# A change to a kernel

A Trainium2 kernel in Tile. Each change is traced through the code before it is run; then its result is given, and at the end why.

## The inputs

From the reference program:

~~~python
D_MODEL = 1024
BATCH = 1
SEQ = 2048
DEPTH = 1
MEM_TOKENS = 256
ROPE_THETA = 10000.0
RMS_EPS = 1e-6
Q_BLOCK = 128
NEG_INF = -1e30
MLA_HEADS = 8
Q_LORA = 256
KV_LORA = 128
MLA_NOPE = 64
MLA_ROPE = 32
MLA_QK = MLA_NOPE + MLA_ROPE
MLA_V = 64
MLA_W = MLA_HEADS * MLA_V
DIFF_HEADS = 4
DIFF_D = 32
DIFF_V = 2 * DIFF_D
DIFF_W = DIFF_HEADS * DIFF_V
MEM_HEADS = 4
MEM_D = 64
MEM_W = MEM_HEADS * MEM_D
D_MIX = MLA_W + DIFF_W + MEM_W
IN_SPLITS = [
    Q_LORA,
    KV_LORA,
    MLA_ROPE,
    DIFF_HEADS * 2 * DIFF_D,
    DIFF_HEADS * 2 * DIFF_D,
    DIFF_W,
    MEM_W,
    D_MIX,
]
D_IN = int(sum(IN_SPLITS))
IN_OFFSETS = [int(v) for v in np.cumsum(IN_SPLITS)[:-1]]
kernel_name = "hymba_mla_diffattn_memory_block"
_drawn_inputs = setup_inputs
def setup_inputs(seed: int = 0) -> dict:
    key = jax.random.key(seed)
    ks = jax.random.split(key, 24)
    f32 = jnp.float32
    def nrm(k, shape, fan_in):
        return jax.random.normal(k, shape, f32) * (fan_in ** -0.5)
    def gain(k, shape):
        return 1.0 + 0.01 * jax.random.normal(k, shape, f32)
    x = jax.random.normal(ks[0], (BATCH, SEQ, D_MODEL), f32)
    mem = jax.random.normal(ks[1], (BATCH, MEM_TOKENS, D_MODEL), f32)
    offsets = jax.random.randint(ks[2], (BATCH, 1), 0, 4096, dtype=jnp.int32)
    positions = offsets + jnp.arange(SEQ, dtype=jnp.int32)[None, :]
    return {
        "x": x,
        "mem": mem,
        "positions": positions,
        "norm_g": gain(ks[3], (DEPTH, D_MODEL)),
        "w_in": nrm(ks[4], (DEPTH, D_MODEL, D_IN), D_MODEL),
        "mla_q_norm_g": gain(ks[5], (DEPTH, Q_LORA)),
        "mla_kv_norm_g": gain(ks[6], (DEPTH, KV_LORA)),
        "w_uq": nrm(ks[7], (DEPTH, Q_LORA, MLA_HEADS * MLA_QK), Q_LORA),
        "w_ukv": nrm(ks[8], (DEPTH, KV_LORA, MLA_HEADS * (MLA_NOPE + MLA_V)), KV_LORA),
        "mla_qn_g": gain(ks[9], (DEPTH, MLA_QK)),
        "mla_kn_g": gain(ks[10], (DEPTH, MLA_QK)),
        "diff_qn_g": gain(ks[11], (DEPTH, DIFF_D)),
        "diff_kn_g": gain(ks[12], (DEPTH, DIFF_D)),
        "diff_lambda": 0.1 * jax.random.normal(ks[13], (DEPTH, 4, DIFF_D), f32),
        "diff_subln_g": gain(ks[14], (DEPTH, DIFF_V)),
        "mem_norm_g": gain(ks[15], (DEPTH, D_MODEL)),
        "w_mem_kv": nrm(ks[16], (DEPTH, D_MODEL, 2 * MEM_W), D_MODEL),
        "mem_qn_g": gain(ks[17], (DEPTH, MEM_D)),
        "mem_kn_g": gain(ks[18], (DEPTH, MEM_D)),
        "w_out": nrm(ks[19], (DEPTH, D_MIX, D_MODEL), D_MIX),
    }
def setup_inputs(seed=0):
    import zlib
    import numpy as np
    out = dict(_drawn_inputs(seed))
    spreads = {}
    factors = {'norm_g': 8.0,
     'mla_q_norm_g': 8.0,
     'mla_kv_norm_g': 8.0,
     'mla_qn_g': 8.0,
     'mla_kn_g': 8.0,
     'diff_qn_g': 8.0,
     'diff_kn_g': 8.0,
     'diff_subln_g': 8.0,
     'mem_norm_g': 8.0,
     'mem_qn_g': 8.0,
     'mem_kn_g': 8.0}
    for name, (base, spread) in spreads.items():
        noise = np.random.default_rng([zlib.crc32(name.encode()), seed]).standard_normal(out[name].shape)
        drawn = base * np.exp(spread * noise) if base else spread * noise
        out[name] = __import__('jax').numpy.asarray(drawn.astype(out[name].dtype))
    for name, factor in factors.items():
        out[name] = (out[name] * factor).astype(out[name].dtype)
    return out
~~~

## The kernel

This version passes the check below. Parts that the changes do not touch are left out, as marked.

~~~python
import math
from contextlib import ExitStack
import numpy as np
import concourse.bass as bass
import concourse.tile as tile
from concourse import mybir
from concourse.masks import make_causal_mask, make_identity, make_lower_triangular
from concourse._compat import with_exitstack
F32 = mybir.dt.float32
F16 = mybir.dt.float16
BF16 = mybir.dt.bfloat16
I32 = mybir.dt.int32
AF = mybir.ActivationFunctionType
ALU = mybir.AluOpType
AX = mybir.AxisListType
P = 128
S = 2048
NT = S // P
NB = 4
DM = 1024
NK = DM // P
EPS = 1e-6
NEG = -1.0e30
WS = 64.0
MS = 32.0
LAM_INIT = 0.8 - 0.6 * math.exp(-0.3 * 0)
def _bc(ap, axis, n):
    ap = ap.unsqueeze(axis)
    shape = list(ap.shape)
    shape[axis] = n
    return ap.broadcast_to(shape)
@with_exitstack
def hybrid_block(ctx: ExitStack, tc: tile.TileContext, x, mem, positions, norm_g, w_in, mla_q_norm_g,
                 mla_kv_norm_g, w_uq, w_ukv, mla_qn_g, mla_kn_g, diff_qn_g, diff_kn_g, diff_lambda,
                 diff_subln_g, mem_norm_g, w_mem_kv, mem_qn_g, mem_kn_g, w_out, out):
    nc = tc.nc
    V, A, G, T, SP = nc.vector, nc.scalar, nc.gpsimd, nc.tensor, nc.sync
    cst = ctx.enter_context(tc.tile_pool(name="cst", bufs=1))
    big = ctx.enter_context(tc.tile_pool(name="big", bufs=22))
    kvp = ctx.enter_context(tc.tile_pool(name="kvp", bufs=5))
    wk = ctx.enter_context(tc.tile_pool(name="wk", bufs=1))
    sm = ctx.enter_context(tc.tile_pool(name="sm", bufs=2))
    dr = ctx.enter_context(tc.tile_pool(name="dr", bufs=1, space=bass.MemoryType.DRAM))
    ps_p = ctx.enter_context(tc.tile_pool(name="ps_p", bufs=2, space=bass.MemoryType.PSUM))
    ps_e = ctx.enter_context(tc.tile_pool(name="ps_e", bufs=3, space=bass.MemoryType.PSUM))
    ps_s = ctx.enter_context(tc.tile_pool(name="ps_s", bufs=2, space=bass.MemoryType.PSUM))
    ps_v = ctx.enter_context(tc.tile_pool(name="ps_v", bufs=1, space=bass.MemoryType.PSUM))
    def stack(shape, name):
        return wk.tile(shape, F16, tag="s2", name=name, bufs=6)
    def bigt(shape, name):
        return big.tile(shape, F16, tag="big", name=name)
    ident = cst.tile([P, P], BF16, name="ident")
    make_identity(nc, ident)
    mask_t = cst.tile([P, P], BF16, name="mask_t")
    make_lower_triangular(nc, mask_t, val=NEG, diag=False)
    mask_e = cst.tile([P, P], BF16, name="mask_e")
    make_causal_mask(nc, mask_e, mask_val=NEG)
    mhalf = cst.tile([P, 1], F32, name="mhalf")
    G.memset(mhalf, -0.5)
    halfpi = cst.tile([P, 1], F32, name="halfpi")
    G.memset(halfpi, math.pi / 2)
    def gain_cols(src, n, name, scale=None, eng=None):
        t = cst.tile([P, n], F32, name=name)
        (eng or SP).dma_start(t, src[0].rearrange("(k p) -> p k", p=P))
        if scale is not None:
            V.tensor_scalar_mul(t, t, scale)
        return t
    def gain_row(src, n, name):
        t = cst.tile([P, n], F32, name=name)
        SP.dma_start(t, src.broadcast_to([P, n]))
        return t
    gx = gain_cols(norm_g, NK, "gx", WS)
    gm = gain_cols(mem_norm_g, NK, "gm", WS, G)
    def rstd_of(ss, shape, name, tag="rstd", eps=EPS):
        r = sm.tile([P, 32 if tag == "rstd" else 8], F32, tag=tag, name=name)
        n = int(np.prod(shape))
        rv = r[:, 0:n]
        if len(shape) == 2:
            rv = rv.rearrange("p (a b) -> p a b", b=shape[1])
        G.tensor_scalar(rv, ss, eps, None, ALU.add)
        m = mhalf
        if len(shape) == 2:
            m = m.unsqueeze(2)
        G.tensor_tensor(rv, rv, m.broadcast_to([P] + list(shape)), ALU.pow)
        return rv
    def stage(name, pool=None):
        if pool is big:
            return big.tile([P, DM], F32, tag="big", name=name)
        if pool is kvp:
            return kvp.tile([P, DM], F32, tag="kT", name=name)
        return wk.tile([P, DM], F32, tag="f4", name=name, bufs=2)
    turned = []
    MPACE = 3
    PACE, NPACE = 6, 6
    def load(dst, src, pace=PACE):
        if 0 < len(turned) < 2 * NPACE:
            with tc.issue_after(turned[max(0, len(turned) - pace)].ins):
                SP.dma_start(dst, src)
        else:
            SP.dma_start(dst, src)
    def fetch_rows(src, name, pool=None, pace=PACE):
        xt = stage(f"xt_{name}", pool)
        load(xt, src, pace)
        return xt
    def turn(dst, src):
        for h in range(2):
            ps = ps_e.tile([P, 512], F32, tag="pe", name="pt")
            for k in range(4):
                T.matmul(ps[:, k * P:k * P + P], lhsT=src[:, (4 * h + k) * P:(4 * h + k + 1) * P], rhs=ident,
                         start=(k == 0), stop=(k == 3), skip_group_check=True)
            d = dst[:, 4 * h:4 * h + 4].rearrange("p k c -> p (k c)")
            last = V.tensor_copy(d, ps) if h else A.activation(d, ps, AF.Copy)
        return last
    def normed_t(xt, name, on_pe=False):
        hi = stack([P, DM], f"xh_{name}")
        ss = sm.tile([P, 1], F32, tag="ss1", name=f"ss_{name}")
        A.activation(hi, xt, AF.Square, scale=1.0 / math.sqrt(DM), accum_out=ss)
        r = rstd_of(ss, [1], f"r_{name}", "rstd_x")
        A.activation(hi, xt, AF.Copy, scale=r)
        ht = bigt([P, 2, NK, P], f"ht_{name}")
        turned.append(turn(ht[:, 0], hi) if on_pe else SP.dma_start_transpose(ht[:, 0], hi))
        lo = stack([P, DM], f"xl_{name}")
        V.scalar_tensor_tensor(lo, xt, r, hi, ALU.mult, ALU.subtract)
        turned.append(turn(ht[:, 1], lo) if on_pe else SP.dma_start_transpose(ht[:, 1], lo))
        return ht
    def load_w(w, cols, gains, name, out, pool=None, ahead=2, pace=PACE):
        n = sum(c for _, c in cols)
        kpu = 2 if n > 256 else 4
        def fetch(i):
            st = stage(f"wst_{name}{i}", pool).rearrange("p (k c) -> p k c", k=2)
            at = 0
            for c0, c in cols:
                load(st[:, :, at:at + c], w[0, 2 * i * P:(2 * i + 2) * P, c0:c0 + c].rearrange("(k p) c -> p k c", p=P), pace)
                at += c
            return st
        sts = [fetch(i) for i in range(ahead - 1)]
        yield 1.0
        for i in range(NK // 2):
            if i + ahead - 1 < NK // 2:
                sts.append(fetch(i + ahead - 1))
                yield 1.0
            st = sts[i]
            if 2 * i % kpu == 0:
                wt = bigt([P, kpu, 2, 1024 // kpu], f"w_{name}{i}")
            for k in range(2):
                g = gains[:, 2 * i + k:2 * i + k + 1]
                dst = wt[:, (2 * i + k) % kpu]
                A.activation(dst[:, 0, :n], st[:, k, :n], AF.Copy, scale=g)
                V.scalar_tensor_tensor(dst[:, 1, :n], st[:, k, :n], g, dst[:, 0, :n], ALU.mult, ALU.subtract)
                out.append(dst)
            yield 1.0
    def project(ps, ht, units, n):
        for k in range(NK):
            wt = units[k]
            T.matmul(ps[:, :n], lhsT=ht[:, 0, k], rhs=wt[:, 0, :n], start=(k == 0), stop=False)
            T.matmul(ps[:, :n], lhsT=ht[:, 0, k], rhs=wt[:, 1, :n], start=False, stop=False)
            T.matmul(ps[:, :n], lhsT=ht[:, 1, k], rhs=wt[:, 0, :n], start=False, stop=(k == NK - 1))
    def project_block(hts, units, n, dst):
        for t in range(4):
            ps = ps_p.tile([P, 512], F32, tag="pp", name="pp")
            project(ps, hts[t], units, n)
            A.activation(dst[:, t, 0:n], ps[:, :n], AF.Copy, scale=1.0 / WS)
            yield 0.01 * n
    def new_qkv(name):
        return wk.tile([P, 4, 256], F32, tag="qkv", name=name, bufs=2)
    def tmp4(name):
        return wk.tile([P, 1024], F32, tag="t4", name=name, bufs=2)
    top = tc.cur_priority
    tc.cur_priority = top + 1000
    g_mk = gain_row(mem_kn_g, 64, "g_mk")
    g_mq = gain_row(mem_qn_g, 64, "g_mq")
    V.tensor_tensor(g_mk, g_mk, g_mq, ALU.mult)
    mk = []
    mv = kvp.tile([P, 2, 4, 130], F16, tag="V", name="mv", bufs=5)
    mem_left = [0]
    def mem_kv():
        units = []
        xts = []
        for t in range(2):
            xts.append(fetch_rows(mem[0, t * P:(t + 1) * P, :], f"m{t}", big, MPACE))
            yield 1.0
        yield from load_w(w_mem_kv, [(0, 512)], gm, "mkv", units, kvp, pace=MPACE)
        hts = []
        for t in range(2):
            hts.append(normed_t(xts[t], f"m{t}"))
            yield 1.0
        kv = tmp4("mem_kv").rearrange("p (t c) -> p t c", t=2)
        for t in range(2):
            ps = ps_p.tile([P, 512], F32, tag="pp", name="pp")
            project(ps, hts[t], units, 512)
            A.activation(kv[:, t, :], ps, AF.Copy, scale=1.0 / WS)
            yield 5.0
        sq = tmp4("mem_sq")[:, 0:512].rearrange("p (t c) -> p t c", t=2)
        A.activation(sq, kv[:, 0:2, 0:256], AF.Square, scale=1.0 / 8.0)
        ss = sm.tile([P, 8], F32, tag="yss", name="mem_ss")
        V.reduce_sum(ss[:, 0:8], sq.rearrange("p t (h d) -> p (t h) d", d=64), axis=AX.X)
        r = rstd_of(ss[:, 0:8], [8], "mem_r", "rstd_x")
        kn = tmp4("mem_kn")[:, 0:512].rearrange("p (t h d) -> p t h d", t=2, d=64)
        rr = _bc(r.rearrange("p (t h) -> p t h", h=4), 3, 64)
        V.tensor_tensor(kn, kv[:, 0:2, 0:256].rearrange("p t (h d) -> p t h d", d=64), rr, ALU.mult)
        kn = kn.rearrange("p t h d -> p (t h) d")
        V.tensor_tensor(kn, kn, _bc(g_mk, 1, 8), ALU.mult)
        s1 = stack([P, 8, 2, 64], "mem_s1")
        s2 = stack([P, 8, 128], "mem_s2")
        A.activation(s1, _bc(kn, 2, 2), AF.Copy)
        V.tensor_tensor(s2[:, :, 0:64], kn, s1[:, :, 0, :], ALU.subtract)
        G.memset(s2[:, :, 64:128], MS)
        mk12 = kvp.tile([P, 2, 2, 4, P], F16, tag="kT", name="mk12")
        mk.extend([mk12[:, 0], mk12[:, 1]])
        SP.dma_start_transpose(mk[0].rearrange("p t h k -> p (t h) k"), s1.rearrange("p a b c -> p (a b c)"))
        SP.dma_start_transpose(mk[1].rearrange("p t h k -> p (t h) k"), s2.rearrange("p a c -> p (a c)"))
        vv = kv[:, 0:2, 256:512].rearrange("p t (h d) -> p t h d", d=64)
        A.activation(mv[:, :, :, 0:64], vv, AF.Copy)
        V.tensor_tensor(mv[:, :, :, 65:129], vv, mv[:, :, :, 0:64], ALU.subtract)
        G.memset(mv[:, :, :, 64:65], WS)
        mem_left.clear()
        yield 1.0
    cos_t = cst.tile([P, NT, 16], F32, name="cos_t")
    sin_t = cst.tile([P, NT, 16], F32, name="sin_t")
    def rope_tables():
        w1 = tmp4("rp1")
        w2 = tmp4("rp2")
        pos_i = w2[:, 768:784].bitcast(I32)
        SP.dma_start(pos_i, positions[0].rearrange("(t p) -> p t", p=P))
        pos_f = w2[:, 784:800]
        V.tensor_copy(pos_f, pos_i)
        inv = np.float32(10000.0) ** (-np.arange(0, 32, 2, dtype=np.float32) / np.float32(32))
        inv_t = w2[:, 800:816]
        for i in range(16):
            G.memset(inv_t[:, i:i + 1], float(inv[i]))
        ang = w1[:, 0:256]
        k = w1[:, 256:512]
        h = w1[:, 512:768]
        r = w1[:, 768:1024]
        a3 = ang.rearrange("p (t f) -> p t f", f=16)
        V.tensor_tensor(a3, _bc(pos_f, 2, 16), _bc(inv_t, 1, NT), ALU.mult)
        magic = 12582912.0
        V.tensor_scalar(k, ang, 1.0 / math.pi, magic, ALU.mult, ALU.add)
        V.tensor_scalar_sub(k, k, magic)
        p1 = 201.0 / 64.0
        p2 = math.pi - p1
        e2 = 2.0 ** (math.floor(math.log2(p2)) - 10)
        p2 = math.floor(p2 / e2) * e2
        p3 = math.pi - p1 - p2
        V.scalar_tensor_tensor(r, k, -p1, ang, ALU.mult, ALU.add)
        V.scalar_tensor_tensor(r, k, -p2, r, ALU.mult, ALU.add)
        V.scalar_tensor_tensor(r, k, -p3, r, ALU.mult, ALU.add)
        V.tensor_scalar(h, k, 0.5, -0.25, ALU.mult, ALU.add)
        V.tensor_scalar_add(h, h, magic)
        V.tensor_scalar_sub(h, h, magic)
        V.scalar_tensor_tensor(h, h, -2.0, k, ALU.mult, ALU.add)
        V.tensor_scalar(h, h, -2.0, 1.0, ALU.mult, ALU.add)
        V.scalar_tensor_tensor(w2[:, 0:256], r, -1.0, r, ALU.mult, ALU.max)
        A.activation(w2[:, 256:512], r, AF.Sin)
        A.activation(w2[:, 512:768], w2[:, 0:256], AF.Sin, scale=-1.0, bias=halfpi)
        V.tensor_tensor(sin_t.rearrange("p t f -> p (t f)"), w2[:, 256:512], h, ALU.mult)
        V.tensor_tensor(cos_t.rearrange("p t f -> p (t f)"), w2[:, 512:768], h, ALU.mult)
    g_dq = gain_row(diff_qn_g, 32, "g_dq")
    g_dk = gain_row(diff_kn_g, 32, "g_dk")
    g_q = gain_row(mla_qn_g, 96, "g_q")
    g_k = gain_row(mla_kn_g, 96, "g_k")
    g_n = cst.tile([P, 64], F32, name="g_n")
    V.tensor_tensor(g_n, g_q[:, 0:64], g_k[:, 0:64], ALU.mult)
    g_wo = cst.tile([P, 1], F32, name="g_wo")
    for i in range(2):
        SP.dma_start(g_wo[64 * i:64 * i + 64, :], diff_subln_g[0].rearrange("(p o) -> p o", o=1))
    V.tensor_scalar_mul(g_wo, g_wo, (1.0 - LAM_INIT) * WS)
    lamw = tmp4("lamw")
    lamt = lamw[:, 0:128].rearrange("p (a b) -> p a b", b=32)
    SP.dma_start(lamt.rearrange("p a b -> p (a b)"), diff_lambda.rearrange("o a b -> o (a b)").broadcast_to([P, 128]))
    lamp = lamw[:, 128:192].rearrange("p (a b) -> p a b", b=32)
    lams = cst.tile([P, 2], F32, name="lams")
    neglam = cst.tile([P, 1], F32, name="neglam")
    V.tensor_tensor(lamp, lamt[:, 0:4:2, :], lamt[:, 1:4:2, :], ALU.mult)
    V.reduce_sum(lams, lamp, axis=AX.X)
    A.activation(lams, lams, AF.Exp)
    V.tensor_tensor(neglam, lams[:, 1:2], lams[:, 0:1], ALU.subtract)
    V.tensor_scalar_sub(neglam, neglam, LAM_INIT)
    tc.cur_priority = top
    def rope_tabs(b, g, name):
        tb = wk.tile([P, 2, 4, 32], F32, tag="rtab", name=f"rt_{name}", bufs=1)
        c = cos_t[:, 4 * b:4 * b + 4, :]
        s = sin_t[:, 4 * b:4 * b + 4, :]
        g1, g2 = _bc(g[:, 0:16], 1, 4), _bc(g[:, 16:32], 1, 4)
        G.tensor_tensor(tb[:, 0, :, 0:16], c, g1, ALU.mult)
        G.tensor_tensor(tb[:, 0, :, 16:32], c, g2, ALU.mult)
        G.tensor_tensor(tb[:, 1, :, 0:16], s, g2, ALU.mult)
        G.tensor_tensor(tb[:, 1, :, 16:32], s, g1, ALU.mult)
        return tb
    def rope(dst, src, tb, nh, eng, name):
        tmp = tmp4(f"rtmp_{name}")[:, 0:128 * nh].rearrange("p (t h d) -> p t h d", t=4, d=32)
        C = _bc(tb[:, 0], 2, nh)
        Sn = _bc(tb[:, 1], 2, nh)
        eng.tensor_tensor(dst, src, C, ALU.mult)
        eng.tensor_tensor(tmp[..., 0:16], src[..., 16:32], Sn[..., 0:16], ALU.mult)
        eng.tensor_tensor(tmp[..., 16:32], src[..., 0:16], Sn[..., 16:32], ALU.mult)
        eng.tensor_tensor(dst[..., 0:16], dst[..., 0:16], tmp[..., 0:16], ALU.subtract)
        eng.tensor_tensor(dst[..., 16:32], dst[..., 16:32], tmp[..., 16:32], ALU.add)
    def rope_in_place(q, tb, nh, eng, tmp):
        tmp = tmp.rearrange("p (t h d) -> p t h d", t=4, d=32)
        C = _bc(tb[:, 0], 2, nh)
        Sn = _bc(tb[:, 1], 2, nh)
        eng.tensor_tensor(tmp[..., 0:16], q[..., 16:32], Sn[..., 0:16], ALU.mult)
        eng.tensor_tensor(tmp[..., 16:32], q[..., 0:16], Sn[..., 16:32], ALU.mult)
        eng.tensor_tensor(q, q, C, ALU.mult)
        eng.tensor_tensor(q[..., 0:16], q[..., 0:16], tmp[..., 0:16], ALU.subtract)
        eng.tensor_tensor(q[..., 16:32], q[..., 16:32], tmp[..., 16:32], ALU.add)
    zsc = dr.tile([3, P, NT, 2 * P], F32, name="zsc")
    part = dr.tile([P, NT, DM], F32, name="part")
    ysc = dr.tile([P, NB, 8, 1024], F16, name="ysc")
    hts = []
    def put_v(vt, ps):
        A.activation(vt[:, :, 0:64], ps, AF.Copy, scale=1.0 / WS)
        V.scalar_tensor_tensor(vt[:, :, 65:129], ps, 1.0 / WS, vt[:, :, 0:64], ALU.mult, ALU.subtract)
    def put_gate(z, ps):
        A.activation(z, ps, AF.Tanh, scale=0.5 / WS)
        V.scalar_tensor_tensor(z, z, 1.0, ps, ALU.add, ALU.mult)
    def new_qb(shape, name):
        return wk.tile(shape, F16, tag="qB", name=name, bufs=5)
    ready = set()
    EB = 1
    class Step:
        pass
    def est_block(st, i, nmap, mcol, lhs, rhs):
        b = st.b
        mx = sm.tile([P, nmap, 4, 2], F32, tag="mx", name=f"mx{i}_{st.name}", bufs=2)
        fold = b >= EB
        for m in range(nmap):
            for t in range(4):
                if fold and t % 2 == 0:
                    er = wk.tile([P, 2, 512], BF16, tag="er", name="er", bufs=1)
                for c in range(b + 1):
                    ps = ps_e.tile([P, 512], F32, tag="pe", name="pe")
                    n = (4 if c < b else t + 1) * P
                    T.matmul(ps[:, 0:n], lhsT=lhs(m, t), rhs=rhs(m, c, n // P), start=True, stop=c < b)
                    if c == b:
                        T.matmul(ps[:, t * P:n], lhsT=ident, rhs=mask_e, start=False, stop=True)
                    if not fold:
# ... lines 339 to 341 left out
                    else:
                        ec = wk.tile([P, 512], BF16, tag="ec", name="ec", bufs=4)
                        A.activation(ec[:, 0:n], ps[:, 0:n], AF.Copy)
                        V.tensor_tensor(er[:, t % 2, 0:n], er[:, t % 2, 0:n], ec[:, 0:n], ALU.max)
                    yield 0.5
                if fold and t % 2:
                    for n in (256, 128, 64):
                        V.tensor_tensor(er[:, :, 0:n], er[:, :, 0:n], er[:, :, n:2 * n], ALU.max)
                    V.reduce_max(mx[:, m, t - 1:t + 1, 0], er[:, :, 0:64], axis=AX.X)
        if b == 1 and not fold:
            mr = sm.tile([P, nmap * 4], F32, tag="mr", name=f"mr{i}_{st.name}", bufs=2)
# ... lines 353 to 358 left out
    def prep_d(st, units):
        g, b, nm = st.g, st.b, st.name
        qk = new_qkv(f"qkv_{nm}")[:, :, 0:256]
        vt = kvp.tile([P, 4, 2, 130], F16, tag="V", name=f"V_{nm}", bufs=5)
        st.z = wk.tile([P, 4, P], F32, tag="zt", name=f"zt_{nm}", bufs=3)
        G.memset(vt[:, :, :, 64:65], 1.0)
        for t in range(4):
            ps = ps_p.tile([P, 512], F32, tag="pp", name="pp")
# ... lines 367 to 371 left out
        sq = tmp4(f"sq_{nm}")
        A.activation(sq.rearrange("p (t c) -> p t c", t=4), qk, AF.Square, scale=1.0 / math.sqrt(32))
        yield 1.0
        ss = sm.tile([P, 32], F32, tag="ss", name=f"ss_{nm}")
# ... lines 376 to 386 left out
        kT = kvp.tile([P, 2, 4, 2, P], F16, tag="kT", name=f"kT_{nm}")
# ... lines 388 to 414 left out
        for i in range(2):
# ... lines 416 to 418 left out
            SP.dma_start_transpose(st.qB[i].rearrange("p t m k -> p (t m) k"), st.qs[i].rearrange("p t m r d -> p (t m r d)"))
            ready.add((st.name, i))
            yield 1.0
    class Map:
        def __init__(self, scale, scores, vtile, njt, diag0, unit, done):
            self.scale, self.scores, self.vtile, self.njt, self.diag0 = scale, scores, vtile, njt, diag0
            self.unit, self.done = unit, done
        def cost(self, j):
            return self.unit * (4 - max(0, j - self.diag0)) / 4
        def head(self, j):
            t0 = max(0, j - self.diag0)
            n = (4 - t0) * P
            ps = ps_s.tile([P, 512], F32, tag="st", name="st")
            self.scores(ps, j, t0, n, j >= self.diag0)
            p32 = wk.tile([P, 512], F32, tag="p32", name="p32", bufs=4)
            plo = wk.tile([P, 512], F16, tag="plo", name="plo", bufs=4)
            phi = p32.bitcast(BF16).rearrange("p (n t) -> p n t", t=2)[:, :, 1]
            A.activation(p32[:, :n], ps[:, :n], AF.Exp, scale=self.scale)
            V.tensor_tensor(plo[:, :n], p32[:, :n], phi[:, :n], ALU.subtract)
            return t0, phi, plo
        def tail(self, j, t0, phi, plo):
            if j == 0:
                self.pv = ps_v.tile([P, 4, P], F32, tag="pv", name="pv")
# ... lines 442 to 453 left out
            rl = sm.tile([P, 4], F32, tag="rl", name="rl", bufs=4)
# ... lines 455 to 457 left out
        def low(self, j, t0, plo):
            pvv, vt = self.pv, self.vtile(j)
            for t in range(t0, 4):
                c = slice((t - t0) * P, (t - t0 + 1) * P)
                last["pv"] = T.matmul(pvv[:, t, 0:65], lhsT=plo[:, c], rhs=vt[:, 0:65], start=False,
                                      stop=(j == self.njt - 1), skip_group_check=True)
    def new_ys(ct, b):
        return wk.tile([P, 2, 4, P], F16, tag="ys", name=f"ys{ct}_{b}", bufs=1)
    def finish(st, y, ct, ys, keep=False):
# ... lines 467 to 470 left out
        yt = wk.tile([P, 2, 4, P], F16, tag="yt", name=f"yt{ct}_{b}", bufs=1)
# ... lines 472 to 474 left out
        else:
            SP.dma_start(ysc[:, b, ct, :], yt.rearrange("p h t k -> p (h t k)"))
            stored.add((b, ct))
        yield 1.0
    last = {}
    stored = set()
    def await_y(b, cs):
        while any((b, c) not in stored for c in cs):
            yield 0.5
    def maps_d(st):
        b = st.b
        y = wk.tile([P, 4, 2, 64], F32, tag="y", name=f"y_{st.name}", bufs=2)
        maps = []
        for m in range(4):
            h = m // 2
            def scores(ps, j, t0, n, diag, m=m, h=h):
                T.matmul(ps[:, :n], lhsT=st.kTs[j // 4][0:97, h, j % 4, m % 2, :], rhs=st.qB[h][0:97, t0:4, m % 2, :],
                         start=True, stop=not diag)
                if diag:
                    T.matmul(ps[:, 0:P], lhsT=ident, rhs=mask_t, start=False, stop=True)
            def done(o, rl, m=m, h=h):
                if m % 2 == 0:
                    V.tensor_tensor(y[:, :, h, :], o, _bc(rl, 2, 64), ALU.mult)
                    return None
                V.tensor_scalar_mul(rl, rl, neglam)
                for t in range(4):
                    V.scalar_tensor_tensor(y[:, t, h, :], o[:, t, :], rl[:, t:t + 1], y[:, t, h, :], ALU.mult, ALU.add)
                return post_d(st, y) if m == 3 else None
            maps.append(Map(1.0 / math.sqrt(32), scores, lambda j, h=h: st.Vs[j // 4][:, j % 4, h, :], 4 * b + 4, 4 * b,
                            0.6, done))
        return maps
    def post_d(st, y):
        y8 = y.rearrange("p t h d -> p (t h) d")
        ss = sm.tile([P, 8], F32, tag="yss", name=f"yss_{st.name}")
# ... lines 509 to 522 left out
    def prep_m(st, units):
        b, nm = st.b, st.name
        qkv = new_qkv(f"qkv_{nm}")[:, :, 0:256]
        for t in range(4):
            ps = ps_p.tile([P, 512], F32, tag="pp", name="pp")
            project(ps, hts[4 * b + t], units, 512)
            A.activation(qkv[:, t], ps[:, 0:256], AF.Copy, scale=1.0 / WS)
            zt = wk.tile([P, 256], F32, tag="zc", name=f"zc2{b}{t}", bufs=2)
# ... lines 531 to 535 left out
        A.activation(sq, qkv, AF.Square, scale=1.0 / 8.0)
        yield 1.0
        ss = sm.tile([P, 32], F32, tag="ss", name=f"ss_{nm}")
# ... lines 539 to 547 left out
        st.qA = kvp.tile([P, 2, 4, 2, P], F16, tag="kT", name=f"qA_{nm}")
# ... lines 549 to 558 left out
    def est_m(st):
# ... lines 560 to 564 left out
        mx = sm.tile([P, 2, 4, 2], F32, tag="mx", name=f"mx_{nm}", bufs=2)
        for i in range(2):
            for t in range(4):
                ps = ps_e.tile([P, 512], F32, tag="pe", name="pe")
# ... lines 569 to 575 left out
            SP.dma_start_transpose(st.qB[i].rearrange("p t m k -> p (t m) k"), qm.rearrange("p t m r d -> p (t m r d)"))
            ready.add((nm, i))
            yield 0.5
    def maps_m(st):
# ... lines 580 to 582 left out
        for i in range(2):
            z = wk.tile([P, 4, P], F32, tag="zt", name=f"zt_{st.name}{i}", bufs=3)
            SP.dma_start(z, zsc[2, :, 4 * st.b:4 * st.b + 4, P * i:P * i + P])
            st.z.append(z)
        for h in range(4):
            def scores(ps, j, t0, n, diag, h=h):
                T.matmul(ps, lhsT=mk[0][:, j, h, :], rhs=st.qA[:, h // 2, :, h % 2, :], start=True, stop=False)
                T.matmul(ps, lhsT=mk[1][:, j, h, :], rhs=st.qB[h // 2][:, :, h % 2, :], start=False, stop=True)
            def done(o, rl, h=h):
                hp, i = h // 2, h % 2
                if i == 0:
                    ys[hp] = wk.tile([P, 4, 2, 64], F32, tag="y", name=f"y_{st.name}{hp}", bufs=2)
                V.tensor_tensor(ys[hp][:, :, i, :], o, _bc(rl, 2, 64), ALU.mult)
                return post_y(st, ys[hp], st.z[hp], 6 + hp) if i else None
            maps.append(Map(1.0 / 8.0, scores, lambda j, h=h: mv[:, j, h, :], 2, 2, 0.8, done))
        return maps
    def post_y(st, y, z, ct):
        yf = y.rearrange("p t h d -> p t (h d)")
        V.tensor_tensor(yf, yf, z, ALU.mult)
        yield 1.0
        yield from finish(st, yf, ct, new_ys(ct, st.b), keep=st.name == steps[-1].name)
    def gates(b, chunk, units):
        for t in range(4):
            ps = ps_p.tile([P, 512], F32, tag="pp", name="pp")
            project(ps, hts[4 * b + t], units, 256)
            zt = wk.tile([P, 256], F32, tag="zc", name=f"zc{chunk}{b}{t}", bufs=2)
            A.activation(zt, ps[:, 0:256], AF.Tanh, scale=0.5 / WS)
            V.scalar_tensor_tensor(zt, zt, 1.0, ps[:, 0:256], ALU.add, ALU.mult)
            SP.dma_start(zsc[chunk, :, 4 * b + t, :], zt)
            yield 2.6
# ... lines 613 to 615 left out
    lkv_d = dr.tile([P, NB, 1024], F16, name="lkv_d")
    lq_d = dr.tile([P, NB, 2048], F16, name="lq_d")
    def f16_tmp(name):
        return tmp4(name).bitcast(F16)
    def kv_latents():
        units = []
        yield from load_w(w_in, [(256, 160)], gx, "lk", units)
        for b in range(NB):
            kl = new_qkv(f"kl{b}")[:, :, 0:160]
            yield from project_block(hts[4 * b:4 * b + 4], units, 160, kl)
            sq = tmp4(f"lsk{b}")[:, 0:640].rearrange("p (t c) -> p t c", t=4)
            A.activation(sq[:, :, 0:128], kl[:, :, 0:128], AF.Square, scale=1.0 / math.sqrt(128))
            A.activation(sq[:, :, 128:160], kl[:, :, 128:160], AF.Square, scale=1.0 / math.sqrt(96))
            yield 1.0
            ss = sm.tile([P, 4], F32, tag="ssl", name=f"sslk{b}")
            sk = cst.tile([P, 4], F32, name=f"sskr{b}")
# ... lines 632 to 636 left out
            kr = cst.tile([P, 4, 32], F32, name=f"krot{b}")
# ... lines 638 to 652 left out
    def q_latents():
        units = []
        yield from load_w(w_in, [(0, 256)], gx, "lq", units)
        for b in range(NB):
# ... lines 657 to 661 left out
            ss = sm.tile([P, 4], F32, tag="ssl", name=f"sslq{b}")
# ... lines 663 to 680 left out
    def load_a_weights():
# ... lines 682 to 694 left out
        for src, rows, n, gains, dst, name in ((w_uq, 2, 768, gq, wuq, "uq"), (w_ukv, 1, 1024, gkv, wukv, "ukv")):
            for c in range(rows):
                f = wk.tile([P, 1024], F32, tag="f4", name=f"f_{name}{c}", bufs=2)
# ... lines 698 to 712 left out
    AB = [int(c) for c in str(13)]
    def new_v(b, nm):
        if b in AB:
            return bigt([P, 4, 2, 130], f"V_{nm}")
        return kvp.tile([P, 4, 2, 130], F16, tag="V", name=f"V_{nm}", bufs=5)
    def prep_a(st):
# ... lines 719 to 725 left out
        for t in range(4):
            ps = ps_p.tile([P, 512], F32, tag="pp", name="pp")
# ... lines 728 to 743 left out
        ss = sm.tile([P, 2, 8], F32, tag="ssa", name=f"ss_{nm}")
        for i, m in enumerate((sqt, knt)):
            sk = m[:, 768:1024].rearrange("p (t h d) -> p t h d", t=2, d=64)
            A.activation(sk, kn[:, 2 * i:2 * i + 2, :, 0:64], AF.Square, scale=1.0 / math.sqrt(96))
            V.reduce_sum(ss[:, 1, 4 * i:4 * i + 4], sk.rearrange("p t h d -> p (t h) d"), axis=AX.X)
        A.activation(sq, q, AF.Square, scale=1.0 / math.sqrt(96))
        yield 1.0
        V.reduce_sum(ss[:, 0, :], sq.rearrange("p t h d -> p (t h) d"), axis=AX.X)
        V.tensor_tensor(kn[..., 0:64], kn[..., 0:64], _bc(_bc(g_n, 1, 2), 1, 4), ALU.mult)
        yield 1.0
        s4 = ss[:, 1, :].rearrange("p (t h) -> p t h", h=2)
        G.tensor_tensor(s4, s4, _bc(ss_kr[b], 2, 2), ALU.add)
        r = rstd_of(ss.rearrange("p a b -> p (a b)"), [16], f"r_{nm}")
        rq = r[:, 0:8].rearrange("p (t h) -> p t h", h=2)
# ... lines 758 to 769 left out
        kT = bigt([P, 2, 4, 2, P], f"kT_{nm}") if b in AB else kvp.tile([P, 2, 4, 2, P], F16, tag="kT", name=f"kT_{nm}")
# ... lines 771 to 790 left out
        for h in range(2):
            yield from est_block(st, h, 1, lambda m: st.qs[h][:, 0, :, 96], lambda m, t: st.qB[h][0:96, 0, t, :],
                                 lambda m, c, n: st.kTs[c][0:96, h, 0:n, 0, :])
            SP.dma_start_transpose(st.qB[h][:, 0], st.qs[h][:, 0].rearrange("p t d -> p (t d)"))
            ready.add((nm, h))
            yield 1.0
    def maps_a(st):
# ... lines 798 to 800 left out
        st.z = wk.tile([P, 4, P], F32, tag="zt", name=f"zt_{st.name}", bufs=3)
        SP.dma_start(st.z, zsc[g // 2, :, 4 * b:4 * b + 4, P * (g % 2):P * (g % 2) + P])
        y = wk.tile([P, 4, 2, 64], F32, tag="y", name=f"y_{st.name}", bufs=2)
        maps = []
        for h in range(2):
            def scores(ps, j, t0, n, diag, h=h):
                kt = st.kTs[j // 4]
                q = st.qB[h]
                T.matmul(ps[:, :n], lhsT=kt[0:97, h, j % 4, 0, :], rhs=q[0:97, 0, t0:4, :], start=True, stop=False)
                T.matmul(ps[:, :n], lhsT=kt[0:96, h, j % 4, 0, :], rhs=q[0:96, 1, t0:4, :], start=False, stop=False)
                T.matmul(ps[:, :n], lhsT=kt[0:96, h, j % 4, 1, :], rhs=q[0:96, 0, t0:4, :], start=False, stop=not diag)
                if diag:
                    T.matmul(ps[:, 0:P], lhsT=ident, rhs=mask_t, start=False, stop=True)
            def done(o, rl, h=h):
                V.tensor_tensor(y[:, :, h, :], o, _bc(rl, 2, 64), ALU.mult)
                return post_y(st, y, st.z, st.g) if h else None
            maps.append(Map(1.0 / math.sqrt(96), scores, lambda j, h=h: st.Vs[j // 4][:, j % 4, h, :], 4 * b + 4, 4 * b,
                            1.0, done))
        return maps
    wout = {}
    def load_wout(cs):
        for c in cs:
            f = wk.tile([P, 1024], F32, tag="f4", name=f"f_wo{c}", bufs=2)
            SP.dma_start(f, w_out[0, c * P:(c + 1) * P, :])
            yield 1.0
            wt = bigt([P, 2, 1024], f"wo{c}")
            s = g_wo if c in (4, 5) else WS
            A.activation(wt[:, 0, :], f, AF.Copy, scale=s)
            V.scalar_tensor_tensor(wt[:, 1, :], f, s, wt[:, 0, :], ALU.mult, ALU.subtract)
            wout[c] = wt
            yield 1.0
    def y_pair(b, c):
        yt = bigt([P, 2, 2, 512], f"yl{b}{c}")
        SP.dma_start(yt.rearrange("p c h k -> p (c h k)"), ysc[:, b, c:c + 2, :].rearrange("p c n -> p (c n)"))
        return yt
    def out_tile(yt, t, hf, acc):
        ps = ps_p.tile([P, 512], F32, tag="pp", name="pp")
        tk = slice(P * t, P * t + P)
        o = slice(512 * hf, 512 * hf + 512)
        n = len(yt)
        for i, (c, y) in enumerate(yt):
            T.matmul(ps, lhsT=y[:, 0, tk], rhs=wout[c][:, 0, o], start=(i == 0), stop=False)
            T.matmul(ps, lhsT=y[:, 0, tk], rhs=wout[c][:, 1, o], start=False, stop=False)
            T.matmul(ps, lhsT=y[:, 1, tk], rhs=wout[c][:, 0, o], start=False, stop=(i == n - 1))
        V.scalar_tensor_tensor(acc, ps, 0.5 / WS, acc, ALU.mult, ALU.add)
    def out_dm():
        yield from load_wout(range(4, 8))
        for b in range(NB):
            yield from await_y(b, range(4, 8))
            yts = [y_pair(b, 4), y_pair(b, 6)]
            yt = [(4 + i, yts[i // 2][:, i % 2]) for i in range(4)]
            for t in range(4):
                i = 4 * b + t
                xr = wk.tile([P, DM], F32, tag="f4", name=f"xr{i}", bufs=2)
                SP.dma_start(xr, x[0, P * i:P * i + P, :])
                yield 0.5
                for hf in range(2):
                    out_tile(yt, t, hf, xr[:, 512 * hf:512 * hf + 512])
                    yield 2.6
                SP.dma_start(part[:, i, :], xr)
        yield from load_wout(range(0, 4))
    def out_a(b):
        yield from await_y(b, range(0, 4))
        yts = [y_pair(b, 0), y_pair(b, 2)]
        yt = [(i, yts[i // 2][:, i % 2]) for i in range(4)]
        for t in range(4):
            i = 4 * b + t
            xr = wk.tile([P, DM], F32, tag="f4", name=f"xa{i}", bufs=2)
            SP.dma_start(xr, part[:, i, :])
            yield 0.5
            for hf in range(2):
                out_tile(yt, t, hf, xr[:, 512 * hf:512 * hf + 512])
                yield 2.6
            SP.dma_start(out[0, P * i:P * i + P, :], xr)
    HELD = 4
    def out_last():
        b = NB - 1
        yield from await_y(b, range(0, 3))
        y01 = y_pair(b, 0)
        y2 = bigt([P, 2, 2, 512], "yl_last")
        SP.dma_start(y2[:, 0].rearrange("p h k -> p (h k)"), ysc[:, b, 2, :])
        last["acc"] = []
        yt = [(0, y01[:, 0]), (1, y01[:, 1]), (2, y2[:, 0])]
        for t in range(4):
            acc = big.tile([P, DM], F32, tag="big", name=f"acc{t}")
            last["acc"].append(acc)
            SP.dma_start(acc, part[:, 4 * b + t, :])
            yield 0.5
            for hf in range(2):
                if 2 * t + hf < 8 - HELD:
                    out_tile(yt, t, hf, acc[:, 512 * hf:512 * hf + 512])
                    yield 2.0
        last["yt"] = yt
    def out_tail():
        b = NB - 1
        with tc.issue_after(last["pv"].ins):
            for k in range(8 - HELD, 8):
                t, hf = k // 2, k % 2
                out_tile(last["yt"], t, hf, last["acc"][t][:, 512 * hf:512 * hf + 512])
        y3 = last["y"].rearrange("p h t k -> p h (t k)")
        for t in range(4):
            i = 4 * b + t
            acc = last["acc"][t]
            for hf in range(2):
                o = slice(512 * hf, 512 * hf + 512)
                out_tile([(3, y3)], t, hf, acc[:, o])
                SP.dma_start(out[0, P * i:P * i + P, o], acc[:, o])
    zcol = 1440
    d_cols = [[(416 + 128 * g, 128), (672 + 128 * g, 128), (928 + 128 * g, 128), (zcol + 512 + 128 * g, 128)]
              for g in range(2)]
    z_cols = [(zcol, 256), (zcol + 256, 256), (zcol + 768, 256)]
    units = {"m": [], "d": []}
    started = []
    def d_prep(st):
        if st.b == 0 and st.g:
            units["d"] = []
            yield from load_w(w_in, d_cols[st.g], gx, f"d{st.g}", units["d"])
        while len(units["d"]) < NK:
            yield 0.5
        yield from prep_d(st, units["d"])
    def d_feed():
        rope_tables()
        yield from load_w(w_in, d_cols[0], gx, "d0", units["d"])
    def x_feed():
        while not started:
            yield 0.5
        xt = fetch_rows(x[0, 4 * P:5 * P, :], "x4")
        for i in range(4, NT):
            nx = fetch_rows(x[0, P * i + P:P * i + 2 * P, :], f"x{i + 1}") if i + 1 < NT else None
            hts.append(normed_t(xt, f"x{i}"))
            xt = nx
            yield 1.0
    def m_prep(st):
        b = st.b
        if b == 0:
            def row(i):
                xts.append(fetch_rows(x[0, P * i:P * i + P, :], f"x{i}", big))
            def norm(i):
                hts.append(normed_t(xts[i], f"x{i}", True))
            xts = []
            row(0)
            lw = load_w(w_in, [(1184, 256), z_cols[2]], gx, "m", units["m"], kvp, 3)
            next(lw)
            row(1)
            norm(0)
            yield next(lw)
            yield next(lw)
            row(2)
            yield next(lw)
            yield next(lw)
            norm(1)
            row(3)
            yield from lw
            norm(2)
            yield 1.0
            norm(3)
            yield 1.0
            started.append(0)
        while len(hts) < 4 * b + 4:
            yield 0.5
        yield from prep_m(st, units["m"])
        if b == 1:
            yield from est_m(steps[0])
        if b:
            yield from est_m(st)
    def a_prep(st):
        if st.g == 0 and st.b == 0:
            yield from load_a_weights()
        yield from prep_a(st)
    def z_feed(chunk):
        zu = []
        yield from load_w(w_in, [z_cols[chunk]], gx, f"z{chunk}", zu)
        for b in range(NB):
            yield from gates(b, chunk, zu)
        z_left.remove(chunk)
    steps = []
    for kind, ng in (("m", 1), ("d", 2), ("a", 4)):
        for g in range(ng):
            for b in range(NB):
                st = Step()
                st.kind, st.g, st.b, st.name = kind, g, b, f"{kind}{g}{b}"
                st.prev = steps[-1] if b else None
                rows = (4 * b + 2.5)
                if kind == "d":
                    st.cost, st.pcost = 4 * (rows * 0.6 + 0.3) + 0.6, 20.5 + 17 + 8 * (b + 1) + (8 if b == 0 else 0)
                    st.maps, st.prep = maps_d, d_prep
                elif kind == "m":
                    st.cost, st.pcost = 4 * 1.8 + 0.4, 27 + 9 + 4 * (0, 2, 1, 1)[b] + (16 if b == 0 else 0)
                    st.maps, st.prep = maps_m, m_prep
                else:
                    st.cost, st.pcost = 2 * (rows + 0.2) + 0.2, 6.4 + 15 + 4 * (b + 1)
                    st.maps, st.prep = maps_a, a_prep
                steps.append(st)
    at, pos = {}, 0.0
    for st in steps:
        at[st.name] = pos
        pos += st.cost
    end = pos
    class Task:
        def __init__(self, gen, total, lo, hi, knee=None):
            self.gen, self.cum = gen, 0.0
            self.points = [(0.0, lo), knee or (0.0, lo), (total, hi)]
        def key(self):
            i = 1 if self.cum >= self.points[1][0] else 0
            (c0, p0), (c1, p1) = self.points[i:i + 2]
            return p0 + (p1 - p0) * min(1.0, (self.cum - c0) / (c1 - c0))
        def advance(self):
            try:
                self.cum += next(self.gen)
                return True
            except StopIteration:
                return False
    LEAD = 11.0
    POST = 8.0
    START = -60.0
    prep_q, lo = [], START
    for st in steps:
        hi = max(at[st.name] - LEAD, lo + 4.0)
        if st.name == "m00":
            hi = -35.0
        prep_q.append((Task(st.prep(st), st.pcost, lo, hi), st))
        lo = hi
    fills = [
        Task(mem_kv(), 24, -55.0, -35.0),
        Task(x_feed(), 12, -50.0, 0.0),
        Task(d_feed(), 8, -10.0, 10.0),
        Task(z_feed(0), 50, at["d00"] - 20.0, at["d03"] + 5.0),
        Task(kv_latents(), 52, at["d03"] + 10.0, at["d10"] - 10.0),
        Task(q_latents(), 72, at["d10"] - 10.0, at["d12"] + 5.0),
        Task(z_feed(1), 50, at["d13"] - 30.0, at["a00"] - 5.0),
        Task(out_dm(), 110, at["a00"] - 15.0, at["a30"] - 20.0,
             (30.0, at["a00"] + 0.0)),
        Task(out_a(0), 23, at["a31"] + 6.0, at["a32"] + 3.0),
        Task(out_a(1), 23, at["a32"] + 4.0, at["a33"] + 3.0),
        Task(out_a(2), 23, at["a33"] + 5.0, at["a33"] + 8.0),
        Task(out_last(), 18, at["a33"] + 16.0, end - 2.0),
    ]
    def unit_list():
        for st in steps:
            while (st.name, 0) not in ready:
                yield None
            c = 0.0
            maps = st.maps(st)
            for k, mp in enumerate(maps):
                while (st.name, 2 * k // len(maps)) not in ready:
                    yield None
                for j in range(mp.njt):
                    yield st, mp, j, at[st.name] + c
                    c += mp.cost(j)
    FP = 150
    QP = 200
    EP = 200
    DEPTH = 2
    ulist = unit_list()
    heads, posts = [], []
    def more_heads():
        while len(heads) < DEPTH:
            u = next(ulist, None)
            if u is None:
                return
            st, mp, j, p0 = u
            heads.append((mp, j, p0, mp.head(j)))
    while True:
        cand = []
        if prep_q:
            cand.append((prep_q[0][0].key(), 0, prep_q[0]))
        for f in fills:
            cand.append((f.key(), 1, f))
        if posts:
            cand.append((posts[0].key(), 1, posts[0]))
        more_heads()
        if heads:
            cand.append((heads[0][2], 2, None))
        if not cand:
            break
        k, kind, it = min(cand, key=lambda v: v[:2])
        if kind == 0:
            tc.cur_priority += EP
            more = it[0].advance()
            tc.cur_priority -= EP
            if not more:
                prep_q.pop(0)
        elif kind == 1:
            off = QP if it in posts else FP
            tc.cur_priority += off
            more = it.advance()
            tc.cur_priority -= off
            if not more:
                (posts if it in posts else fills).remove(it)
        else:
            mp, j, p0, h = heads.pop(0)
            more_heads()
            post = mp.tail(j, *h)
            if post is not None:
                posts.append(Task(post, 6.0, p0 + 1, p0 + POST))
                if len(posts) > 1:
                    while posts[0].advance():
                        pass
                    posts.pop(0)
    out_tail()
_INS = ['x', 'mem', 'positions', 'norm_g', 'w_in', 'mla_q_norm_g', 'mla_kv_norm_g', 'w_uq', 'w_ukv', 'mla_qn_g',
        'mla_kn_g', 'diff_qn_g', 'diff_kn_g', 'diff_lambda', 'diff_subln_g', 'mem_norm_g', 'w_mem_kv', 'mem_qn_g',
        'mem_kn_g', 'w_out']
def kernel(**inputs):
    import concourse.bacc as bacc
    from concourse.bass_utils import run_bass_kernel_spmd
    nc = bacc.Bacc("TRN2", target_bir_lowering=False, num_devices=1)
    arrays, args = {}, []
    for name in _INS:
        a = np.ascontiguousarray(inputs[name])
        arrays[f"in_{name}_dram"] = a
        args.append(nc.dram_tensor(f"in_{name}_dram", a.shape, mybir.dt.from_np(a.dtype), kind="ExternalInput").ap())
    args.append(nc.dram_tensor("out_0_dram", (1, S, DM), F32, kind="ExternalOutput").ap())
# ... lines 1114 to 1118 left out
~~~

## The check

Each version is built for the chip and then run in the instruction-level simulator with its race detector on. The run must end, and the outputs must be finite and agree with the reference within bounds. A version can fail by a data race, a semaphore race, a deadlock, NaN or inf, wrong values, a read of memory that it has not written, or a refusal by the build. The simulator fills memory that was never written with NaN and refuses most reads of bytes that still belong to an earlier tile. Tile gives a tile its slot at its first write; tiles of one tag take their slots in the order in which the code first writes them, while other ready work may be reordered; a deadlock over slots is found when the kernel is built.

## Change 1, to the kernel above

~~~diff
--- before.py
+++ after.py
@@ -57,8 +57,6 @@
     make_causal_mask(nc, mask_e, mask_val=NEG)
     mhalf = cst.tile([P, 1], F32, name="mhalf")
     G.memset(mhalf, -0.5)
-    halfpi = cst.tile([P, 1], F32, name="halfpi")
-    G.memset(halfpi, math.pi / 2)
     def gain_cols(src, n, name, scale=None, eng=None):
         t = cst.tile([P, n], F32, name=name)
         (eng or SP).dma_start(t, src[0].rearrange("(k p) -> p k", p=P))
@@ -250,9 +248,10 @@
         V.tensor_scalar_sub(h, h, magic)
         V.scalar_tensor_tensor(h, h, -2.0, k, ALU.mult, ALU.add)
         V.tensor_scalar(h, h, -2.0, 1.0, ALU.mult, ALU.add)
-        V.scalar_tensor_tensor(w2[:, 0:256], r, -1.0, r, ALU.mult, ALU.max)
-        A.activation(w2[:, 256:512], r, AF.Sin)
-        A.activation(w2[:, 512:768], w2[:, 0:256], AF.Sin, scale=-1.0, bias=halfpi)
+        V.scalar_tensor_tensor(ang, r, -1.0, r, ALU.mult, ALU.max)
+        V.tensor_scalar(k, ang, -1.0, math.pi / 2, ALU.mult, ALU.add)
+        V.tensor_copy(ang, r)
+        A.activation(w2[:, 256:768], w1[:, 0:512], AF.Sin)
         V.tensor_tensor(sin_t.rearrange("p t f -> p (t f)"), w2[:, 256:512], h, ALU.mult)
         V.tensor_tensor(cos_t.rearrange("p t f -> p (t f)"), w2[:, 512:768], h, ALU.mult)
     g_dq = gain_row(diff_qn_g, 32, "g_dq")
@@ -918,8 +917,10 @@
         while len(units["d"]) < NK:
             yield 0.5
         yield from prep_d(st, units["d"])
+    def tables():
+        rope_tables()
+        yield 1.0
     def d_feed():
-        rope_tables()
         yield from load_w(w_in, d_cols[0], gx, "d0", units["d"])
     def x_feed():
         while not started:
@@ -1022,6 +1023,7 @@
         lo = hi
     fills = [
         Task(mem_kv(), 24, -55.0, -35.0),
+        Task(tables(), 1, -45.0, -45.0),
         Task(x_feed(), 12, -50.0, 0.0),
         Task(d_feed(), 8, -10.0, 10.0),
         Task(z_feed(0), 50, at["d00"] - 20.0, at["d03"] + 5.0),
~~~

### Trace

1. The hunks, in order.
 - Hunk 1 removes the `halfpi` tile ([P,1] F32 in `cst`) and its `G.memset`.
 - Hunk 2, in `rope_tables`: |r| goes to `ang` (w1 columns 0:256) instead of `w2[:, 0:256]`. `k` (w1 256:512) becomes π/2 − |r|. `ang` is then overwritten by r. One Sin reads w1 0:512 and writes w2 256:768.
 - Hunk 3 adds a generator `tables()` that calls `rope_tables()` and yields 1.0; `d_feed` loses the call.
 - Hunk 4 adds `Task(tables(), 1, -45.0, -45.0)` between `mem_kv` and `x_feed`.

2. Is `halfpi` used elsewhere? Its only printed use was `bias=halfpi`, which is removed. The omitted parts are attention and latent code with no evident need for it. `mhalf` remains for `rstd_of`.

3. Values in hunk 2. At `V.scalar_tensor_tensor(ang, r, -1.0, r, ALU.mult, ALU.max)`, is the old `ang` still needed? Its last reader is the first reduction, `V.scalar_tensor_tensor(r, k, -p1, ang, ...)`, earlier in program order. `k` is last read by `V.scalar_tensor_tensor(h, h, -2.0, k, ...)`, also earlier. So both are dead, and Tile orders the write after those reads.
 `V.tensor_scalar(k, ang, -1.0, math.pi / 2, ALU.mult, ALU.add)` gives π/2 − |r|, the argument formerly formed inside the activation. Then `V.tensor_copy(ang, r)` replaces |r|, after k has read it. w1 0:256 holds r and 256:512 holds π/2 − |r|.

4. The Sin: input `w1[:, 0:512]`, output `w2[:, 256:768]`, both [128,512] F32. Output columns 256:512 are sin(r), 512:768 cos(r), which are the ranges the two final multiplies read. Range: k rounds ang/π, so |r| ≤ about π/2 and the second half lies in about [0, π/2]. The arguments equal the old ones up to one rounding. w2 columns 768:816 hold pos and inv, untouched. Column 0:256 of w2 is now unwritten; does anything read it? No printed line does.

5. The sign h: for k even, h = 0.5k−0.25 rounds to k/2, so k−2h = 0 and the sign is 1; for odd, it is −1. This is computed before `k` is overwritten. The slice h (512:768) is outside the Sin read.

6. The task's key. `self.points = [(0.0, lo), knee or (0.0, lo), (total, hi)]` gives (0,-45),(0,-45),(1,-45). In `key`, cum=0 ≥ 0, so i=1 and the division is by 1−0: no zero division. The key is −45. First `advance` traces everything and yields 1.0; the second raises StopIteration and the task is removed by `fills.remove(it)`. While iterating, `cand` is rebuilt each trip, so removal is safe.

7. Is the table traced before its readers? `cos_t` and `sin_t` are read in `rope_tabs`, from diff prep, the latents and `prep_a`. `prep_d` b=0 also waits for `units["d"]` from `d_feed`, which begins at −10. A −45 task is the minimum candidate before any −10 one. Heads only enter with p0 ≥ 0. So the table is written first.

8. Slots: `tmp4` tag "t4", bufs=2, 4 KiB each. `lamw` is written at setup, then w1 and w2, with `mem_kv` also taking `kv`, `sq`, `kn`. Can `tables` split a live set in `mem_kv`? Its `kv` stays live through `sq`, `kn` and the `vv` reads, while w1 and w2 must both be live. If `kv` were held when w1/w2 come, w2 would wait for `kv`'s release, whose last reader would be traced later, after kn.
 
9. Where is `mem_kv` at −45? Its key is −55 + 20·cum/24, so it passes −45 at cum 12. Yields: rows 1,1 (2); load_w with ahead=2: 1 first, then i=0,1,2 give 2 each, i=3 gives 1, so 8 in all (cum 10); hts 1,1 (cum 12). At cum 12 the key is exactly −45. The next advance would allocate `kv` and project t=0, yielding 5.0.

10. The tie: `min(cand, key=lambda v: v[:2])` compares (−45, 1) for both, and min keeps the first, and `fills` lists `mem_kv` first. Floating point: −55 + 20·min(1, 12/24) = −55+10 = −45.0 exactly. So `mem_kv` goes first: it takes `kv` and writes t=0, cum 17, key −40.83. Then `tables` at −45 runs, before the rest of `mem_kv`.

11. Recheck of the count in step 9: the `yield 1.0` after `sts` gives 1; trips i=0..2 satisfy i+1<4, each 1+1; i=3 gives 1. Total 8, confirmed. Each advance returns its own yield, so cum 12 follows the second `normed_t`.

12. Consequence: among `lamw`, the tables' tiles and those of `mem_kv`, the t4 order is `lamw`, `kv`, w2, w1, `sq`, `kn`. The first writes are `pos_i` into w2, then `a3` into w1. With two slots, w2 takes one and `kv` holds the other.
 w2 is released after the `sin_t`/`cos_t` multiplies, which need the Sin of w1. `kv` is released after all its readers, which include `A.activation(sq, kv[:, 0:2, 0:256], ...)` and `V.tensor_tensor(kn, kv...)`. Those write `sq` and `kn`, which are t4 tiles first written after w1 in code order. So w1 waits for `kv`, `kv` for `sq` and `kn`, and those for w1. Can priority reorder it? Within one tag the first writes keep code order, so no.

13. Could `prep_m`'s temporaries change this? Parts of `prep_m` are left out, but any t4 tile there only adds to the queue and frees no slot that `kv` holds.

14. Forecast: the arithmetic and table ordering hold. The tie at −45.0 places the tables inside `mem_kv`'s live range of `kv`, and the two t4 slots close a cycle that the build should report as a deadlock. It rests on printed lines and is met on every schedule.

Verdict before the run: it deadlocks (chance of passing: 6 in 100).

### Result

The version deadlocked.

~~~text
DeadlockException: Deadlock detected!
Tile xt_x8_648 (needed by I-649, InstDMACopy from kernel.py::98) is waiting for a slot of tag 'f4' of pool 'wk' (bufs=2); all of that tag's slots are held by xt_x6_514, xt_x7_608.
Tile rp1_558 (needed by I-578, InstTensorTensor from kernel.py::234) is waiting for a slot of tag 't4' of pool 'wk' (bufs=2); all of that tag's slots are held by mem_kv_531, rp2_559.
Tile V_d10_5809 (needed by I-5811, InstMemset from kernel.py::363) is waiting for a slot of tag 'V' of pool 'kvp' (bufs=5); all of that tag's slots are held by V_d00_1750, V_d01_2205, V_d02_2832, V_d03_3955, mv_110.
If the tiles on a line above must be live at the same time, raise bufs= for their tag or give some of them another tag.
  line 1116, in kernel: with tile.TileContext(nc, schedule_with_timeline_sim=True) as tc:
~~~

## Trying a fix

Step 12 of the trace already found this fault: `rp1_558` waits for a `t4` slot while `mem_kv_531` and `rp2_559` hold both, and `kv` cannot be released until later `t4` tiles are written. The `f4` and `V` lines are likely followers. The tables need a key outside `kv`'s life.

~~~diff
--- before.py
+++ after.py
@@ -1024,5 +1024,5 @@
     fills = [
         Task(mem_kv(), 24, -55.0, -35.0),
-        Task(tables(), 1, -45.0, -45.0),
+        Task(tables(), 1, -35.0, -35.0),
         Task(x_feed(), 12, -50.0, 0.0),
         Task(d_feed(), 8, -10.0, 10.0),
~~~

`mem_kv` yields 23 in all, so its last key is -35.83 and it is fully traced before -35. `m00` never exceeds -35 and wins the tie by kind, so it ends first too. `rp1` and `rp2` then follow closed `t4` lives, still ahead of `d_feed` at -10. The risk is `m01`, which may advance once at -35; its left-out lines likely yield before any `t4` tile. A value fault in the merged Sin could also show now. Chance of passing: 88 in 100.

The patched version passed the check.

The run confirms that `Task(tables(), 1, -35.0, -35.0)` cures the fault for the check, with both Sin arguments in one call; the patched version was not run on a chip. It gives up the key -45.0, at which the tables were traced in the middle of `mem_kv`; they are still traced earlier than in `d_feed`. The forecast guessed at left-out lines of `prep_m`. A third `bufs` in `tmp4` is another place to mend, untested for space.

## Why change 1 failed

First writes within one tag keep code order, as the check states. When a tile is released only after later tiles of its tag are written, another set of tiles of that tag may be traced in between only if the slots left beside the held tile are enough for as many of that set as must be live at once. Here one slot was left, and `w1` and `w2` must both be live.

`kv` is held across a `yield 5.0` and needs `mem_sq` and `mem_kn` after it. Before the change, `rope_tables` was called in `d_feed`, whose key starts at -10.0, after all of `mem_kv`. That distance between keys protected the two slots; nothing in `tmp4` did.

On a chip. The build stops while the instructions are being ordered, so no program exists and nothing reaches a chip.

The trace in hindsight. Steps 8 to 12 decided it: the exact tie at -45.0, the list order that breaks it, and the two `t4` slots held by `kv` and `rp2`.

Recounted: 2 + 8 + 2 = 12 and -55 + 10 = -45.0; after 5.0 more, cum 17 gives -40.83. These hold.

Step 8 says that, with `kv` held, "w2 would wait for `kv`'s release"; the message has `w2` as a holder and `w1` waiting, as step 12 derives. Step 2 passed over left-out lines with "no evident need for it", a guess about `halfpi` that the patched version's pass bears out. Step 13 reasoned about left-out lines of `prep_m`; no tile of theirs is among the listed `t4` holders.

To carry over. When a change moves a block that takes several tiles of a small-`bufs` tag into a scheduler of interleaved generators, compute which generator is mid-way at that key, and count the tiles of that tag it still holds and has yet to request.
